# A change to a kernel

A Trainium2 kernel in Tile. Each change is traced through the code before it is run; then its result is given, and at the end why.

## The inputs

From the reference program:

~~~python
D_MODEL = 1024
BATCH = 1
SEQ = 2048
DEPTH = 1
CHUNK = 64
MEM_LEN = 256
FOX_HEADS = 8
FOX_HEAD_DIM = 64
FOX_WIDTH = FOX_HEADS * FOX_HEAD_DIM
POOL_WIDTH = D_MODEL - FOX_WIDTH
POOL_WINDOWS = (2, 4, 8, 16)
POOL_GROUPS = len(POOL_WINDOWS)
POOL_GROUP_DIM = POOL_WIDTH // POOL_GROUPS
IN_COLS = 3 * FOX_WIDTH + POOL_WIDTH + FOX_HEADS
MEM_HEADS = 4
MEM_HEAD_DIM = 128
MEM_WIDTH = MEM_HEADS * MEM_HEAD_DIM
D_FF = ((-(-8 * D_MODEL // 3) + 255) // 256) * 256
Q_BLOCK = 128
EPS = 1e-6
kernel_name = "fox_pool_hybrid_encoder"
_drawn_inputs = setup_inputs
def setup_inputs(seed: int = 0) -> dict:
    key = jax.random.key(seed)
    ks = jax.random.split(key, 24)
    f32 = jnp.float32
    D = D_MODEL
    def nrm(k, shape, fan_in):
        return jax.random.normal(k, shape, f32) * (fan_in ** -0.5)
    def gain(k, shape):
        return 1.0 + 0.05 * jax.random.normal(k, shape, f32)
    return {
        "x": jax.random.normal(ks[0], (BATCH, SEQ, D), f32),
        "mem": jax.random.normal(ks[1], (BATCH, MEM_LEN, D), f32),
        "g_mix": gain(ks[2], (DEPTH, D)),
        "w_in": nrm(ks[3], (DEPTH, D, IN_COLS), D),
        "b_forget": 3.0 + 0.5 * jax.random.normal(ks[4], (DEPTH, FOX_HEADS), f32),
        "g_q_fox": gain(ks[5], (DEPTH, FOX_HEAD_DIM)),
        "g_k_fox": gain(ks[6], (DEPTH, FOX_HEAD_DIM)),
        "w_pool": nrm(ks[7], (DEPTH, POOL_GROUPS, POOL_GROUP_DIM, POOL_GROUP_DIM), POOL_GROUP_DIM),
        "pool_scale": gain(ks[8], (DEPTH, POOL_WIDTH)),
        "w_out": nrm(ks[9], (DEPTH, D, D), D),
        "g_mem_q": gain(ks[10], (DEPTH, D)),
        "g_mem_kv": gain(ks[11], (DEPTH, D)),
        "w_mem_q": nrm(ks[12], (DEPTH, D, MEM_WIDTH), D),
        "w_mem_kv": nrm(ks[13], (DEPTH, D, 2 * MEM_WIDTH), D),
        "g_q_mem": gain(ks[14], (DEPTH, MEM_HEAD_DIM)),
        "g_k_mem": gain(ks[15], (DEPTH, MEM_HEAD_DIM)),
        "w_mem_out": nrm(ks[16], (DEPTH, MEM_WIDTH, D), MEM_WIDTH),
        "g_ffn": gain(ks[17], (DEPTH, D)),
        "w_gate_up": nrm(ks[18], (DEPTH, D, 2 * D_FF), D),
        "w_down": nrm(ks[19], (DEPTH, D_FF, D), D_FF),
    }
def setup_inputs(seed=0):
    import zlib
    import numpy as np
    out = dict(_drawn_inputs(seed))
    spreads = {}
    factors = {'g_q_fox': 6.075,
     'g_k_fox': 5.966,
     'g_mem_q': 8.0,
     'g_mem_kv': 8.0,
     'g_q_mem': 8.0,
     'g_k_mem': 8.0,
     'g_ffn': 8.0}
    for name, (base, spread) in spreads.items():
        noise = np.random.default_rng([zlib.crc32(name.encode()), seed]).standard_normal(out[name].shape)
        drawn = base * np.exp(spread * noise) if base else spread * noise
        out[name] = __import__('jax').numpy.asarray(drawn.astype(out[name].dtype))
    for name, factor in factors.items():
        out[name] = (out[name] * factor).astype(out[name].dtype)
    return out
~~~

## The kernel

This version passes the check below. Parts that the changes do not touch are left out, as marked.

~~~python
from contextlib import ExitStack
import concourse.bass as bass
import concourse.tile as tile
from concourse import mybir
from concourse.masks import make_identity
from concourse._compat import with_exitstack
F32 = mybir.dt.float32
F32R = mybir.dt.float32r
AF = mybir.ActivationFunctionType
ALU = mybir.AluOpType
AX = mybir.AxisListType
PSUM = bass.MemoryType.PSUM
DRAM = bass.MemoryType.DRAM
P = 128
S = 2048
D = 1024
KD = D // P
NT = S // P
H = 8
DH = 64
FOXW = H * DH
POOLW = D - FOXW
NG = 4
MEM = 256
MH = 4
MW = MH * P
# ... lines 27 to 30 left out
QKVF = 3 * FOXW + H
ZB = QKVF // 4
@with_exitstack
def block_kernel(ctx: ExitStack, tc: tile.TileContext, x, xT, memT, cols, rows, w_qkvf, w_p, w_pool, w_out,
                 w_mem_q, w_mem_kv, w_mem_out, w_gu, w_down, g_ffn_row, out):
# ... lines 36 to 38 left out
    act, dve, pool, pe, sp = nc.scalar, nc.vector, nc.gpsimd, nc.tensor, nc.sync
    def opened(stack, name, bufs=1, **kw):
        return stack.enter_context(tc.tile_pool(name=name, bufs=bufs, reuse_waits="tile", **kw))
    def f(ap):
        return ap.bitcast(F32)
    def sub_hi(lo, src, hi, eng=None):
        (eng or dve).tensor_tensor(out=lo, in0=src, in1=f(hi), op=ALU.subtract)
    def mm3(ps, st, mv, first, last, goes_on=False):
        (sh, sl), (mh, ml) = st, mv
# ... lines 48 to 50 left out
    def rsqrt(outp, ms, inv_n=None):
        if inv_n is not None:
            pool.tensor_scalar(out=ms, in0=ms, scalar1=inv_n, scalar2=EPS, op0=ALU.mult, op1=ALU.add)
        else:
            pool.tensor_scalar(out=ms, in0=ms, scalar1=EPS, scalar2=None, op0=ALU.add)
        n = ms.shape[-1]
        pool.tensor_tensor(out=outp, in0=ms, in1=mhalf[:, :n], op=ALU.pow)
    cst = opened(ctx, "cst")
    dr = opened(ctx, "dr", space=DRAM)
# ... lines 60 to 62 left out
    sp.dma_start(rowt[:], rows.partition_broadcast(P))
    g_mix, g_mem_q, g_mem_kv = (colt[:, 8 * i:8 * i + 8] for i in range(3))
    pscale, gq_mem, gk_mem = colt[:, 24:28], colt[:, 28:29], colt[:, 29:30]
    gqf, gkf, bfor = rowt[:, 0:64], rowt[:, 64:128], rowt[:, 128:136]
    pinv = rowt[:, 136:200].rearrange("p (g t) -> p g t", g=NG)
# ... lines 68 to 73 left out
    gffn = cst.tile([P, KD], F32, name="gffn")
    sp.dma_start(gffn[:], g_ffn_row.rearrange("(k p) -> p k", p=P))
    mhalf = cst.tile([P, 16], F32, name="mhalf")
    pool.memset(mhalf[:], -0.5)
    gqs = cst.tile([P, 2, DH], F32, name="gqs")
    dve.tensor_scalar(out=gqs[:, 0, :], in0=gqf, scalar1=-(DH ** -0.5), scalar2=None, op0=ALU.mult)
    dve.tensor_copy(gqs[:, 1, :], gkf)
    gqm = cst.tile([P, 1], F32, name="gqm")
# ... lines 82 to 88 stand in the diff
    mkvd = dr.tile([4, P, 1024], F32, name="mkvd")
    catT = [dr.tile([FOXW, 512], F32, name=f"catT{n}") for n in range(4)]
    poolT = [dr.tile([POOLW, 512], F32, name=f"poolT{n}") for n in range(4)]
    osum = {f"t{n}": dr.tile([P, 4, 512], F32, name=f"wo_t{n}") for n in range(1, 5)}
    h1d = [dr.tile([P, D], F32, name=f"h1d{n}") for n in range(NT)]
    h2d = [dr.tile([P, D], F32, name=f"h2d{n}") for n in range(NT)]
    xTk = xT.rearrange("(k p) t -> p k t", p=P)
    B = 256
    hps = ExitStack()
    hpa = opened(hps, "hpa")
    def slab(n, pl=None, dt=F32):
        n = ("qs", "kh", "kl", "cb")[n]
        return (pl or hpa).tile([P, S], dt, tag=n, name=n, bufs=1)
    pd = [dr.tile([P, NG, 512], F32, name=f"pd{n}") for n in range(4)]
    rstdd = [dr.tile([P, 4], F32, name=f"rstdd{n}") for n in range(4)]
    xstack, lstack = ExitStack(), ExitStack()
    zp = opened(lstack, "zp")
    jp = opened(lstack, "jp")
    xp = opened(xstack, "xp", side="right")
    class Slots:
        def __init__(self, pl, shape, name, n):
            self.pl, self.shape, self.name = pl, shape, name
            self.free = list(range(n))
        def take(self, dt):
            n = self.free.pop(0)
# ... lines 114 to 125 stand in the diff
        while len(xlow) > 4:
            xsl.free.append(xlow.pop(0))
        tiles = []
        for q in qs:
            n, raw = xsl.take(F32)
            sp.dma_start(raw[:], src[:, 2 * q:2 * q + 2, b * B:(b + 1) * B])
            tiles.append((n, raw))
        return tiles
    def x_split(tiles, part=None, qs=range(4)):
        for q in qs:
            n, raw = tiles[q]
            hi = xp.tile([P, 2, B], F32R, tag="xhi", name="xhi", bufs=8)
            act.copy(hi[:], raw[:])
            if part is not None:
                sq = part.v if q == 0 else zp.tile([P, 4, P], F32, tag="st", name="sq", bufs=4)[:].rearrange("p a c -> p (a c)")
                act.activation(sq.rearrange("p (a t) -> p a t", a=2), raw[:], AF.Square, scale=1.0 / 32.0)
                if q:
                    pool.tensor_tensor(out=part.v, in0=part.v, in1=sq, op=ALU.add)
            m, lo = xsl.take(F32R)
            sub_hi(lo[:], raw[:], hi[:])
            xsl.free.append(n)
            xlow.append(m)
            tiles[q] = hi, lo
    def x_part(tiles, k):
        return tuple(t_[:, k % 2] for t_ in tiles[k // 2])
    def x_parts(tiles):
        return tuple(zip(*(x_part(tiles, k) for k in range(KD))))
    def split_gain(hi, lo, raw, gain):
        act.activation(hi, raw, AF.Copy, scale=gain)
        dve.scalar_tensor_tensor(out=lo, in0=raw, scalar=gain, in1=f(hi), op0=ALU.mult, op1=ALU.subtract)
    def split(hi, lo, raw, gain=None, eng=None):
        if gain is None:
            act.copy(hi, raw)
            sub_hi(lo, raw, hi, eng)
        else:
            split_gain(hi, lo, raw, gain)
    tt = lambda o, a_, b_, op, e_=dve: e_.tensor_tensor(out=o, in0=a_, in1=b_, op=op)
    cdr = cd[:].rearrange("(h i) t -> h (i t)", h=H)
    def load_values(h):
# ... lines 165 to 181 stand in the diff
        was = ExitStack()
# ... lines 183 to 191 stand in the diff
        THIRDS = [slice(n * QKVF // 3, (n + 1) * QKVF // 3) for n in range(3)]
        def load_w_in(k):
            if k < KD - 1:
                w_raw[k] = wsl.take(F32)
                sp.dma_start(w_raw[k][1][:], w_qkvf[k * P:(k + 1) * P, :])
            else:
# ... lines 198 to 200 left out
        def split_w_in(k):
            whi[k] = wa.tile([P, QKVF], F32R, tag=f"wh{k}", name=f"wh{k}", bufs=1)
            wlo[k] = wsl.take(F32R)[1]
            if k < KD - 1:
                split(whi[k][:], wlo[k][:], w_raw[k][1][:], g_mix[:, k:k + 1])
                wsl.free.append(w_raw[k][0])
            else:
                for s, cs in zip(w_raw[k], THIRDS):
                    split(whi[k][:, cs], wlo[k][:, cs], s.t[:, :cs.stop - cs.start], g_mix[:, k:k + 1])
                    s.free()
# ... lines 211 to 213 left out
        def split_w_p(k):
            split(wph[k], wpl[k], wp_raw[k].v, g_mix[:, k:k + 1])
            wp_raw[k].free()
        def project_p(hs, ls, zs, ks, gs=range(NG)):
            per = NG // len(zs)
            for k, g in ([(k, g) for k in ks for g in range(NG)] if per == 1 else
                         [(k, g) for g in gs for k in ks]):
                mm3(zs[g // per][:, g % per], (wph[k][:, g * P:(g + 1) * P], wpl[k][:, g * P:(g + 1) * P]),
                    (hs[k], ls[k]), k == 0, k == KD - 1)
        msx2 = small([P, NT, 2], "msx2")
        msx = small([P, NT], "msx")
        rows_in = {}
        def load_rows(i):
            rows_in[i] = [Slot() for _ in range(2)]
            for a, s in enumerate(rows_in[i]):
                sp.dma_start(s.v, x[i * P:(i + 1) * P, a * TB:(a + 1) * TB])
        def square_rows(i):
            for a, s in enumerate(rows_in.pop(i)):
                act.activation(s.v, s.v, AF.Square, scale=1.0 / 32.0, accum_out=msx2[:, i, a:a + 1])
                s.free()
        def row_stats(T):
            qs_ = slice(4 * T, 4 * T + 4)
            tt(msx[:, qs_], msx2[:, qs_, 0], msx2[:, qs_, 1], ALU.add, pool)
            rsqrt(rstd[:, qs_], msx[:, qs_])
            sp.dma_start(rstdd[T][:], rstd[:, qs_])
        NB = S // B
        places = [slab(n, dt=F32R) for n in range(4)]
        for k in range(KD):
            wph[k], wpl[k] = (places[2 * c + k // 4][:, k % 4 * 512:(k % 4 + 1) * 512] for c in range(2))
        def keep_p(b, zs, i):
            st = stage("pst")
            st2 = st[:].rearrange("p a c -> p (a c)").rearrange("p (a c) -> p a c", a=2)
            if len(zs) == NG:
# ... lines 247 to 251 left out
        xt = []
        for q in range(4):
            xt += x_load(0, qs=(q,))
# ... lines 255 to 257 left out
        zs = [zpp.tile([P, 2, B], F32, tag="z", name="zp", bufs=4) for _ in range(NG)]
        for k in range(KD):
            if k % 2 == 0:
                x_split(xt, qs=(k // 2,))
            split_w_p(k)
            project_p(*x_parts([xt[k // 2]] * 4), zs, (k,))
        load_w_in(0)
        x_split(nxt_raw)
        stores = [keep_p(0, zs, i) for i in range(2)]
        xt = nxt_raw
        for b in range(1, NB):
            hs, ls = x_parts(xt)
            nxt_raw = x_load((b + 1) % NB)
            load_w_in(b)
            for s_ in stores:
                s_()
            zs = [zpp.tile([P, 2, B], F32, tag="z", name="zp", bufs=4) for _ in range(2)]
            if b >= 2:
                load_rows(b - 2)
            project_p(hs, ls, zs, range(KD), (0, 1))
            split_w_in(b - 1)
            x_split(nxt_raw)
            stores = [keep_p(b, zs, 0)]
            project_p(hs, ls, zs, range(KD), (2, 3))
            if b >= 2:
                square_rows(b - 2)
            stores.append(keep_p(b, zs, 1))
            xt = nxt_raw
        split_w_in(NB - 1)
        row_stats(0)
        for s_ in stores:
            s_()
        def project(i, j, hs, ls, ns):
            zps = {n: zpp.tile([P, ZB], F32, tag="z", name="zps", bufs=4) for n in ns}
            ts = slice(j * P, (j + 1) * P)
            for n in ns:
                sl = slice(n * ZB, (n + 1) * ZB)
                for k in range(KD):
                    mm3(zps[n][:], (hs[k][:, ts], ls[k][:, ts]), (whi[k][:, sl], wlo[k][:, sl]), k == 0, k == KD - 1)
            return zps
        def scaled(i, zps):
            z = slab(i % 2)
            for n in zps:
                act.activation(z[:, n * ZB:(n + 1) * ZB], zps[n][:], AF.Copy, scale=rstd[:, i:i + 1])
            return z
        def normed_heads(i, z):
            vq = slab(3)
            vr = vq[:, :1024].bitcast(F32R).rearrange("p (h a d) -> p h a d", h=H, a=2)
            zv = z[:, 1024:1536].rearrange("p (h d) -> p h d", h=H)
            act.copy(vr[:, :, 0, :], zv)
            sub_hi(vr[:, :, 1, :], zv, vr[:, :, 0, :])
            sp.dma_start(vd[:, :, i, :].rearrange("h p c -> p h c"), vq[:, :1024].rearrange("p (h c) -> p h c", h=H))
            dve.tensor_tensor(out=fl[:, :, i], in0=z[:, 1536:1544], in1=bfor, op=ALU.add)
            qn = vq[:, 1024:]
            qf = qn.rearrange("p (h d) -> p h d", d=DH)
            act.activation(qn, z[:, :1024], AF.Square, scale=0.125)
            ms = small([P, 2 * H], "zms", 2)
            dve.tensor_reduce(out=ms[:], in_=qf, axis=AX.X, op=ALU.add)
            rq = small([P, 2 * H], "zrq", 2)
            rsqrt(rq[:], ms[:])
            return z, qn, rq
        def split_heads(z, qn, rq):
            qf = qn.rearrange("p (h d) -> p h d", d=DH)
            qa = qn.rearrange("p (a h d) -> p a h d", a=2, h=H)
            dve.tensor_tensor(out=qf, in0=z[:, :1024].rearrange("p (h d) -> p h d", d=DH),
                              in1=rq[:].unsqueeze(2).to_broadcast([P, 2 * H, DH]), op=ALU.mult)
            dve.tensor_tensor(out=qa, in0=qa, in1=gqs[:].unsqueeze(2).to_broadcast([P, 2, H, DH]),
                               op=ALU.mult)
            zr = slab(2, dt=F32R)[:].rearrange("p (h a d) -> p h a d", h=2 * H, a=2)
            act.copy(zr[:, :, 0, :], qf)
            sub_hi(zr[:, :, 1, :], qf, zr[:, :, 0, :])
            return zr
        def to_heads(i, zr, qs):
            for q in qs:
                st = stage("st")
                tp = tpp.tile([P, 4, P], F32, tag="tp", name="tp", bufs=3)
                for e in range(4):
# ... lines 335 to 341 stand in the diff
            sp.dma_start(raw.v.rearrange("p (g c) -> p g c", g=NG), w_pool.rearrange("g c d -> c g d"))
            wpool.extend(Slot(F32R) for _ in range(2))
            split(wpool[0].v, wpool[1].v, raw.v)
            raw.free()
        def window_load(g, T):
            if g == 0:
                rbs[T] = Slot()
                sp.dma_start(rbs[T].v, rstdd[T].rearrange("t q -> (t q)").partition_broadcast(P))
            s = Slot()
            sp.dma_start(s.t[:, HIS:], pd[T][:, g])
            return s
        quad = lambda v: v.rearrange("p (k c) -> p k c", k=4)
        def window(g, T, s):
            pT = s.t
            tt(quad(pT[:, HIS:]), quad(pT[:, HIS:]), rbs[T].v.rearrange("p (t q) -> p q t", q=4), ALU.mult)
            if g == NG - 1:
                rbs.pop(T).free()
            if T == 0:
                dve.memset(pT[:, :HIS], 0.0)
            else:
                dve.tensor_copy(pT[:, :HIS], tails[g][:])
            if T < NTB - 1:
                dve.tensor_copy(tails[g][:], pT[:, TB:])
            cur = s
            for st in range(g + 1):
                sh = 1 << st
                lead = 2 * sh - 1
                nx = Slot()
                tt(nx.t[:, lead:], cur.t[:, lead:], cur.t[:, lead - sh:HIS + TB - sh], ALU.add)
                if cur is not s:
                    cur.free()
                cur = nx
            if T == 0:
                fix = small([P, HIS], "fix")
                tt(fix[:], cur.t[:, HIS:2 * HIS], pinv[:, g], ALU.mult)
                tt(fix[:], fix[:], pT[:, HIS:2 * HIS], ALU.subtract)
            mixed = pT[:, HIS:]
            dve.scalar_tensor_tensor(out=mixed, in0=cur.t[:, HIS:], scalar=1.0 / (2 << g), in1=mixed,
                                     op0=ALU.mult, op1=ALU.subtract)
            if T == 0:
                dve.tensor_copy(pT[:, HIS:2 * HIS], fix[:])
            cur.free()
            mh, ml = Slot(F32R), Slot(F32R)
            split(mh.v, ml.v, mixed)
            s.free()
            return mh, ml
        def pooled(g, T, mx):
            ps = one_bank()
            gs = slice(g * P, (g + 1) * P)
            mm3(ps[:], (wpool[0].v[:, gs], wpool[1].v[:, gs]), tuple(m.v for m in mx), True, True)
            for m in mx:
                m.free()
            po = Slot()
            def rest():
                act.activation(po.v, ps[:], AF.Copy, scale=pscale[:, g:g + 1])
                pool.dma_start(poolT[T][g * P:(g + 1) * P, :], po.v)
                po.free()
            return rest
        def out_sums_load(n):
            k, cs = n // 2, slice(n % 2 * B, (n % 2 + 1) * B)
            r = [Slot() for _ in range(3)]
            for c in range(2):
                r0 = c * FOXW + k * P
                sp.dma_start(r[c].v.rearrange("p (a c) -> p a c", a=2),
                             w_out[r0:r0 + P, :].rearrange("p (a c) -> p a c", a=2)[:, :, cs])
            return r
        def out_sums(n, r):
            k, cs = n // 2, slice(n % 2 * B, (n % 2 + 1) * B)
            b11, b12 = r[0].v[:, :B], r[0].v[:, B:]
            b21, b22 = r[1].v[:, :B], r[1].v[:, B:]
            t3 = r[2].v[:, :B]
            tt(t3, b22, b12, ALU.subtract)
            tt(b12, b12, b11, ALU.subtract)
            tt(b22, b22, b12, ALU.subtract)
            tt(b21, b21, b22, ALU.subtract)
            for nm, v in (("t3", t3), ("t1", b12), ("t2", b22), ("t4", b21)):
                pool.dma_start(osum[nm][:, k, cs], v)
            for s in r:
                s.free()
        def cumulated():
            HN = H * NT
            sa, sb = Slot(), Slot()
            cp = [sa.t[:, n * HN:(n + 1) * HN] for n in range(4)] + [sb.t[:, :HN]]
            utri, e, mn = cp[:3]
            tots, car = (t_.rearrange("p (h i) -> p h i", h=H) for t_ in cp[3:])
            pool.affine_select(out=utri, in_=ones[:], pattern=[[1, P]], compare_op=ALU.is_ge, fill=0.0, base=0,
                               channel_multiplier=-1)
            pool.memset(cp[4], 0.0)
            yield
            flv = fl[:].rearrange("p h i -> p (h i)")
            dve.tensor_scalar(out=mn, in0=flv, scalar1=0.0, scalar2=None, op0=ALU.min)
            dve.scalar_tensor_tensor(out=e, in0=mn, scalar=2.0, in1=flv, op0=ALU.mult, op1=ALU.subtract)
            act.activation(e, e, AF.Exp)
            act.activation(e, e, AF.Ln, bias=ones[:, 0:1], scale=1.0)
            yield
            dve.tensor_tensor(out=e, in0=mn, in1=e, op=ALU.subtract)
            yield
            tot = one_bank()
            pe.matmul(tot[:, :HN], lhsT=ones[:], rhs=e, start=True, stop=True)
            dve.tensor_copy(cp[3], tot[:, :HN])
            for i in range(1, NT):
                pool.tensor_tensor(out=car[:, :, i:i + 1], in0=car[:, :, i - 1:i], in1=tots[:, :, i - 1:i], op=ALU.add)
            yield
            loc = one_bank()
            pe.matmul(loc[:, :HN], lhsT=utri, rhs=e, start=True, stop=True)
            dve.tensor_tensor(out=e, in0=loc[:, :HN], in1=cp[4], op=ALU.add)
            yield
            ctp = one_bank()
            pe.transpose(ctp[:, :P], e, ident[:])
            dve.tensor_copy(mn, ctp[:, :P])
# ... lines 452 to 476 stand in the diff
                if k == 0:
                    kvb[a, m] = zpp.tile([P, MW], F32, tag="z", name=f"kv{m}{a}", bufs=4)
# ... lines 479 to 489 stand in the diff
            for j in range(2):
# ... lines 491 to 543 stand in the diff
            for c in range(2):
                pe.matmul(ssp[:, m:m + 1], lhsT=mpart.v[:, c * B + m * P:c * B + (m + 1) * P], rhs=ones[:, 0:1], start=c == 0,
# ... lines 546 to 573 stand in the diff
        mks, msk = ([Slot() for _ in range(2)] for _ in range(2))
        heads_of = lambda v: v.rearrange("p (h d) -> p h d", h=MH)
        for m in range(2):
            act.activation(mks[m].v, kvb[0, m][:], AF.Copy, scale=mr[:, m:m + 1])
# ... lines 578 to 584 stand in the diff
        for m in range(2):
            ms = small([P, MH], "mkms", 2)
            dve.tensor_reduce(out=ms[:], in_=heads_of(msk[m].v), axis=AX.X, op=ALU.add)
            rk.append(small([P, MH], "mkr", 2))
            rsqrt(rk[m][:], ms[:], 1.0 / P)
        split_kv(12)
        kv(10)
        split_kv(13)
        kv(11)
        for m in range(2):
            tt(heads_of(mks[m].v), heads_of(mks[m].v), rk[m][:].unsqueeze(2).to_broadcast([P, MH, P]), ALU.mult)
        split_kv(14)
        kv(12)
        split_kv(15)
        kv(13)
        mkv = [kvp.tile([P, 1024], F32R, name=f"mkv{n}") for n in range(4)]
        mkh, mkl = (t_[:].rearrange("p (h m) -> p h m", h=MH) for t_ in mkv[:2])
        mvh, mvl = (t_[:].rearrange("p (m c) -> p m c", m=2) for t_ in mkv[2:])
        for m in range(2):
# ... lines 604 to 606 left out
            ms_ = slice(m * P, (m + 1) * P)
            split_gain(mkh[:, :, ms_], mkl[:, :, ms_], tp[:], gk_mem)
        for n in range(14, 16):
            kv(n)
        for n in range(2):
            pool.dma_start(mkvd[n], f(mkv[n][:]))
        for m in range(2):
# ... lines 614 to 627 stand in the diff
        sp.dma_start(raw, src[i // 4][:, i % 4 * P:(i % 4 + 1) * P].rearrange("(k p) t -> p k t", p=P))
    def load_first_pair():
        v = hp.tile([P, NT, P], F32R, tag="v", name="v", bufs=2)
        raw = [f(v[:, 4 * n:4 * n + 4]) for n in range(2)]
        lo = hp.tile([P, 4, P], F32R, tag="cm", name="x12l", bufs=3)
        hi = hp.tile([P, 4, P], F32R, tag="cm", name="x12h", bufs=3)
# ... lines 634 to 636 left out
        first_pair["x12"] = hi[:], lo[:]
        return raw
    def split_first_pair(raw):
        first_pair["raw"] = [r.rearrange("p k t -> p (k t)") for r in raw]
        for r, nm in zip(raw, ("x11", "x12")):
            hi, lo = first_pair[nm]
            act.copy(hi, r)
# ... lines 644 to 651 stand in the diff
        aps = opened(c0, "aps", space=PSUM)
        due = []
        def later(n, fn):
            due.append([n, fn])
        def tick():
            for e_ in due:
# ... lines 658 to 661 left out
        def score_items(unit):
            h, b = unit["u"]
            qs, kh, kl, cb, v = unit["head"]
            unit["l"] = l = tpool.tile([P, 4, 2], F32, tag="l", name="l", bufs=4)
            pool.memset(l[:], 0.0)
            unit["rows"] = []
            for q in range(4):
# ... lines 669 to 671 left out
                unit["rows"].append(s)
                cm = hp.tile([P, 512], F32, tag="cm", name="cm", bufs=3)
                w_ = (q + 1) * P
                pool.affine_select(out=cm[:, :w_], in_=cb[:, 512 * b:512 * b + w_], pattern=[[-1, w_]],
                                   compare_op=ALU.is_ge, fill=BIG, base=q * P, channel_multiplier=1)
                mx = tpool.tile([P, 5], F32, tag="mx", name="mx", bufs=8)
                for c in range(b + 1):
                    w = min(512, n - 512 * c)
                    wn = max(256, w)
                    cs = slice(512 * c, 512 * c + w)
                    ps = sps.tile([P, 512], F32, tag="s", name="sps", bufs=3)
                    for a, kk in enumerate((kh, kl)):
                        pe.matmul(ps[:, :wn], lhsT=qs[:, i * P:(i + 1) * P], rhs=kk[:, 512 * c:512 * c + wn],
                                  start=(a == 0), stop=(a == 1))
                    dve.tensor_tensor_reduce(out=s[:, cs], in0=ps[:, :w], in1=(cm[:, :w] if c == b else cb[:, cs]),
                                             scale=1.0, scalar=BIG, op0=ALU.add, op1=ALU.min, accum_out=mx[:, c:c + 1])
                    if c == b:
                        ng = mx[:, 4:5] if b else mx[:, 0:1]
                        if b:
                            later(3, lambda mx=mx, ng=ng: dve.tensor_reduce(out=ng, in_=mx[:, :b + 1], axis=AX.X,
                                                                             op=ALU.min))
                        def expo(s=s, l=l, q=q, ng=ng, n=n, g=0):
                            w2 = min(1024, n - 1024 * g)
                            sl = slice(1024 * g, 1024 * g + w2)
# ... lines 696 to 725 left out
        def value_items(unit):
# ... lines 727 to 743 left out
            for j in range(nk):
# ... lines 745 to 749 left out
                ph = tpool.tile([P, 512], F32R, tag="ph", name="ph", bufs=5)
                pl = tpool.tile([P, 512], F32R, tag="pl", name="pl", bufs=5)
                if qa < q0:
                    for t_ in (ph, pl):
                        pool.memset(f(t_[:, qa * P:q0 * P]), 0.0)
                sl = slice(q0 * P, 512)
                nchunk[0] += 1
                lag = LAG
                if nchunk[0] % SHARE == 0 and 0 < j < nk - 4:
                    lag += 2
                    pf = tpool.tile([P, 512], F32, tag="pf", name="pf", bufs=2)
                    act.copy(pf[:], tp[:])
                    pool.tensor_tensor(out=ph[:], in0=pf[:], in1=ones[:, 0:1].to_broadcast([P, 512]), op=ALU.mult)
                    sub_hi(pl[:], pf[:], ph[:], pool)
                else:
                    act.copy(ph[:, sl], tp[:, sl])
                    sub_hi(pl[:, sl], tp[:, sl], ph[:, sl])
                wait.append([lag, (j, qa, ph, pl)])
# ... lines 768 to 773 left out
        heads = {0: (*head0, v0)}
        units = [dict(u=(h, b)) for h in range(H) for b in range(NT // 4)]
        def halves(pl):
            t_ = [slab(n, pl, F32R) for n in range(4)]
            return [(t_[n // 4][:, n % 4 * 512:(n % 4 + 1) * 512], t_[2 + n // 4][:, n % 4 * 512:(n % 4 + 1) * 512])
                        for n in range(8)]
        def load_out_quarters():
            parts = halves(hpa)
            for n, (hi, lo) in enumerate(parts):
                ob[("b11", "b21")[n // 4], n % 4] = hi, lo
                def load(n=n, hi=hi, lo=lo):
                    raw = spool.tile([P, 512], F32, tag="s0", name="wor", bufs=4)
                    sp.dma_start(raw[:], w_out[n * P:(n + 1) * P, :512])
                    later(14, lambda: split(hi, lo, raw[:], eng=pool))
                later(4 + 4 * n, load)
        def load_out_sums():
            parts = halves(hpb)
            for c in range(4):
                nm = ("t2", "t1")[c // 2]
                raw = spool.tile([P, 1024], F32, tag="s1", name="wos", bufs=4)
                sp.dma_start(raw[:].rearrange("p (k c) -> p k c", k=2), osum[nm][:, 2 * (c % 2):2 * (c % 2) + 2])
                for n in range(2 * c, 2 * c + 2):
                    ob[nm, n % 4] = hi, lo = parts[n]
                    later(11 + 3 * n, lambda hi=hi, lo=lo, v=raw[:, n % 2 * 512:(n % 2 + 1) * 512]: split(hi, lo, v))
# ... lines 798 to 804 stand in the diff
                elif h + 1 == H and b == 3:
                    load_out_quarters()
                un["head"] = heads[h]
                yield from score_items(un)
            raw = load_first_pair()
            later(9, lambda: split_first_pair(raw))
# ... lines 811 to 814 left out
        with in_order(EN.DVE, EN.Activation, EN.SP):
            sg, vg = all_scores(), all_values()
            lead, more = 0, True
            while True:
                if more and lead < LEAD:
                    n = next(sg, None)
                    more = n is not None
                    lead += more
                else:
                    n = next(vg, None)
                    if n is None:
# ... lines 826 to 830 left out
    def turn(bank, src, n, hi, lo, gain=None):
        for q in range(0, n, 4):
# ... lines 833 to 835 left out
            if gain is None:
                act.copy(hi(q), tp[:])
                sub_hi(lo(q), tp[:], hi(q))
            else:
                act.activation(hi(q), tp[:], AF.Copy, scale=gain)
                dve.scalar_tensor_tensor(out=lo(q), in0=tp[:], scalar=gain, in1=f(hi(q)), op0=ALU.mult,
                                         op1=ALU.subtract)
    FT = 512
    hTd = [dr.tile([KD, P, FT], F32, name=f"hTd{n}") for n in range(S // FT)]
    actd = [[dr.tile([P, FT], F32, name=f"act{t}b{n}") for n in range(S // FT)] for t in range(NF)]
    SLABS = ("s2", "s1", "x11", "x12")
    NK = NF // 2
    wsum = [{f"t{n}": dr.tile([P, FT], F32, name=f"wt{n}k{k}") for n in range(1, 5)} for k in range(NK)]
    act_sum = [[{f"s{n}": dr.tile([P, FT], F32, name=f"as{n}k{k}p{p_}") for n in range(1, 5)} for k in range(NK)]
               for p_ in range(2)]
    late_d = {op: [dr.tile([P, FT], F32, name=f"{op}d{j}") for j in range(4)] for op in ("s3", "s4")}
    ops = {}
    def slab_op(op):
        n = SLABS.index(op)
        hi, lo = (slab(2 * (n % 2) + c, (hpa, hpb)[n // 2], F32R) for c in range(2))
        ops[op] = [(hi[:, j * FT:(j + 1) * FT], lo[:, j * FT:(j + 1) * FT]) for j in range(4)]
    def token_ops(ps_, j, raw, names, eng=dve):
# ... lines 858 to 895 left out
        raw = pl.tile([P, KD, 2, P], F32, tag=tag, name="graw", bufs=2 if tag == "v" else 1)
# ... lines 897 to 944 left out
    def tile_place(i, pl):
        h1s[i] = (f(pair_place(7)[:]).rearrange("p a c -> p (a c)") if i % 6 == 2 else
                  pl.tile([P, D], F32, tag=f"h1{i % 6}", name="h1", bufs=1)[:])
# ... lines 948 to 958 left out
    def transposed(src, n, hi, lo, gain=None, bank=tp_bank):
# ... lines 960 to 1131 left out
    with mstack, ExitStack() as c0:
# ... lines 1133 to 1141 left out
        def weights_tm(pm, pTh, pTl, j):
            ts = slice(j * P, (j + 1) * P)
# ... lines 1144 to 1158 left out
        def mem_out(i, h1, mo, a):
            ts = slice((i % 2) * P, (i % 2 + 1) * P)
            as_ = slice(a * 512, (a + 1) * 512)
# ... lines 1162 to 1188 left out
        with in_order(EN.SP):
            pts, mod, wm = {}, {}, {}
# ... lines 1191 to 1193 left out
            for n in range(2, NT + 1):
# ... lines 1195 to 1215 left out
                if 0 <= i < NT:
                    if i % 2 == 0:
                        pts[i // 2] = [ptp.tile([P, MH, 2, B], F32R, tag=t, name=t, bufs=1) for t in ("pTh", "pTl")]
# ... lines 1219 to 1235 left out
                        wm[h, a] = hi, lo = [w4.tile([P, 512], F32R, name=f"wm{h}{a}{c}") for c in "hl"]
# ... lines 1237 to 1250 left out
            head = weight_ops(head_raw)
# ... lines 1252 to 1254 left out
    with hps, ExitStack() as c0:
# ... lines 1256 to 1316 left out
        def gate_up(ps_, between, follow, head, turned=0):
# ... lines 1318 to 1372 left out
        def down(ps_, between):
# ... lines 1374 to 1377 left out
            as_ = lambda nm: lambda k: act_sum[ps_][k][nm][:]
# ... lines 1379 to 1384 left out
            for n, (xs, wsrc, banks, begins, to) in enumerate(products):
# ... lines 1386 to 1399 left out
                def take(j, fresh):
                    o = outs[to][j]
                    dve.tensor_tensor(out=o, in0=ps[j], in1=o, op=ALU.add)
                    if not fresh or to == "21":
                        rows_, cs = place(j)
                        pool.dma_start(out[rows_, cs], o)
# ... lines 1406 to 1487 left out
def kernel(**inputs):
# ... lines 1489 to 1492 left out
    for name, a in _laid_out(inputs).items():
        arrays[f"in_{name}_dram"] = a
        args.append(nc.dram_tensor(f"in_{name}_dram", a.shape, mybir.dt.from_np(a.dtype), kind="ExternalInput").ap())
    args.append(nc.dram_tensor("out_0_dram", (S, D), F32, kind="ExternalOutput").ap())
# ... lines 1497 to 1500 left out
~~~

## The check

Each version is built for the chip and then run in the instruction-level simulator with its race detector on. The run must end, and the outputs must be finite and agree with the reference within bounds. A version can fail by a data race, a semaphore race, a deadlock, NaN or inf, wrong values, a read of memory that it has not written, or a refusal by the build. The simulator fills memory that was never written with NaN and refuses most reads of bytes that still belong to an earlier tile. Tile gives a tile its slot at its first write; tiles of one tag take their slots in the order in which the code first writes them, while other ready work may be reordered; a deadlock over slots is found when the kernel is built. The race detector takes semaphore waits and drains, with what follows from them, as order. Queue order serves between TensorE's matmuls and transposes, except in the row-tile case below; on another engine it does not order a compute instruction's write after an earlier compute instruction's read, whatever the distance. It also counts as data races, when nothing orders them, two engines on one PSUM bank and 32-partition quadrant, reads included; two matmuls from different row tiles of one tiling mode into one bank and quadrant; and two Pool instructions in which different Q7 cores both read or both write the same 16 partitions, the cores being counted from each operand's start partition. A wait on an engine's compute instruction covers its earlier compute instructions. Most reads of SBUF or PSUM bytes last written under another tensor's name are refused, padding included.

## Change 1, to the kernel above

~~~diff
--- before.py
+++ after.py
@@ -82,7 +82,7 @@
     dve.tensor_scalar(out=gqm[:], in0=gq_mem, scalar1=P ** -0.5, scalar2=None, op0=ALU.mult)
     rstd = cst.tile([P, NT], F32, name="rstd")
     fl = cst.tile([P, H, NT], F32, name="fl")
-    qkT = [dr.tile([4, P, S], F32, name=f"qkT{n}") for n in range(2 * H // 4)]
+    qkT = [[dr.tile([4, P, 512], F32, name=f"qkT{n}t{t}") for t in range(4)] for n in range(2 * H // 4)]
     vd = dr.tile([H, P, NT, P], F32, name="vd")
     cd = dr.tile([P, P], F32, name="cd")
     ld = [dr.tile([P, 4], F32, name=f"ld{n}") for n in range(4 * H)]
@@ -114,12 +114,14 @@
             return n, self.pl.tile(self.shape, dt, tag=f"{self.name}{n}", name=f"{self.name}{n}", bufs=1)
     HIS, TB, NTB = 16, 512, 4
     jsl = Slots(jp, [P, TB + HIS], "jl", 14)
+    jobs_in = [jsl]
     class Slot:
         def __init__(self, dt=F32):
-            self.n, self.t = jsl.take(dt)
+            self.of = jobs_in[0]
+            self.n, self.t = self.of.take(dt)
             self.v = self.t[:, :TB]
         def free(self):
-            jsl.free.append(self.n)
+            self.of.free.append(self.n)
     xsl = Slots(xp, [P, 2, B], "xl", 9)
     xlow = []
     def x_load(b, src=xTk, qs=range(4)):
@@ -165,17 +167,23 @@
         v = hp.tile([P, NT, P], F32R, tag="v", name="v", bufs=2)
         sp.dma_start(f(v[:]), vd[h])
         return v
-    def load_head(h, pl, queue=sp):
+    def load_head_part(h, head, n):
+        qs, kh, kl, cb = head
+        m, ts = h % 4, slice(512 * n, 512 * (n + 1))
+        sp.dma_start(f(qs[:, ts]), qkT[h // 4][n][m])
+        for a in range(2):
+            as_ = slice(a * DH, (a + 1) * DH)
+            sp.dma_start(f(kh[as_, ts]), qkT[2 + h // 4][n][m, :DH])
+            sp.dma_start(f(kl[as_, ts]), qkT[2 + h // 4][n][m, DH:])
+    def load_gates(h, cb):
+        sp.dma_start(cb[:], cdr[h].partition_broadcast(P))
+    def load_head(h, pl, parts=range(4)):
         qs, kh, kl = (slab(n, pl, F32R) for n in range(3))
         cb = slab(3, pl)
-        for lo, hi in ((0, 512), (512, 1536), (1536, S)) if h == 0 else ((0, S),):
-            ts = slice(lo, hi)
-            queue.dma_start(f(qs[:, ts]), qkT[h // 4][h % 4, :, ts])
-            for a in range(2):
-                as_ = slice(a * DH, (a + 1) * DH)
-                queue.dma_start(f(kh[as_, ts]), qkT[2 + h // 4][h % 4, :DH, ts])
-                queue.dma_start(f(kl[as_, ts]), qkT[2 + h // 4][h % 4, DH:, ts])
-            queue.dma_start(cb[:, ts], cdr[h, ts].partition_broadcast(P))
+        for n in parts:
+            load_head_part(h, (qs, kh, kl, cb), n)
+        if len(parts) == 4:
+            load_gates(h, cb)
         return qs, kh, kl, cb
     head0 = []
     with xstack, in_order(EN.DVE, EN.Activation, EN.Pool, EN.SP):
@@ -183,9 +191,10 @@
         wa = opened(was, "wa", side="right")
         tpp = opened(xstack, "tpp", space=PSUM)
         zpp = opened(xstack, "zpp", space=PSUM)
-        small = lambda shape, tag, bufs=1: zp.tile(shape, F32, tag=tag, name=tag, bufs=bufs)
+        here = [zp]
+        small = lambda shape, tag, bufs=1: here[0].tile(shape, F32, tag=tag, name=tag, bufs=bufs)
         one_bank = lambda: tpp.tile([P, 512], F32, tag="ss", name="ss", bufs=1)
-        stage = lambda name: zp.tile([P, 4, P], F32, tag="st", name=name, bufs=4)
+        stage = lambda name: here[0].tile([P, 4, P], F32, tag="st", name=name, bufs=4 if here[0] is zp else 3)
         whi, wlo, w_raw = [None] * KD, [None] * KD, [None] * KD
         wph, wpl, wp_raw = [None] * KD, [None] * KD, [None] * KD
         wsl = Slots(wa, [P, QKVF], "wl", KD)
@@ -335,7 +344,7 @@
                     pe.transpose(tp[:, e, :].bitcast(F32R),
                                  zr[:, 4 * q + e].rearrange("p a d -> p (a d)"), identr[:])
                 act.copy(st[:], tp[:])
-                sp.dma_start(qkT[q][:, :, i * P:(i + 1) * P].rearrange("h p t -> p h t"), st[:])
+                sp.dma_start(qkT[q][i // 4][:, :, i % 4 * P:(i % 4 + 1) * P].rearrange("h p t -> p h t"), st[:])
         wpool, rbs, tails = [], {}, [small([P, HIS], f"tail{g}") for g in range(NG)]
         def pool_weights():
             raw = Slot()
@@ -452,25 +461,24 @@
             sp.dma_start(cd[:], mn)
             yield
         kvraw, kvw, kvb = {}, {}, {}
-        EARLY = 3
+        EARLY = 8
         def load_kv(n):
             a, k = divmod(n, KD)
             s = Slot() if n < EARLY else None
-            kvraw[n] = v = s.v if s else kvp.tile([P, MW], F32, tag="kr", name="kr", bufs=8)[:]
-            kvraw[n, "s"] = s
-            sp.dma_start(v, w_mem_kv[k * P:(k + 1) * P, a * MW:(a + 1) * MW])
+            kvraw[n] = s, s.v if s else kvp.tile([P, MW], F32, tag="kr", name="kr", bufs=8)[:]
+            sp.dma_start(kvraw[n][1], w_mem_kv[k * P:(k + 1) * P, a * MW:(a + 1) * MW])
         def split_kv(n):
             k = n % KD
-            if n < EARLY:
+            s, raw = kvraw.pop(n)
+            if n < 2:
                 hl = [Slot(F32R) for _ in range(2)]
-                kvw[n] = tuple(s.v for s in hl)
-                kvraw[n, "hl"] = hl
+                kvw[n] = tuple(h_.v for h_ in hl)
             else:
                 t_ = kvp.tile([P, 2, MW], F32R, tag="kw", name="kw", bufs=8)
                 kvw[n] = t_[:, 0], t_[:, 1]
-            split(*kvw[n], kvraw[n], g_mem_kv[:, k:k + 1])
-            if n < EARLY:
-                kvraw[n, "s"].free()
+            split(*kvw[n], raw, g_mem_kv[:, k:k + 1])
+            if s:
+                s.free()
         def kv(n):
             a, k = divmod(n, KD)
             for m in range(2):
@@ -479,11 +487,11 @@
                 mh, ml = x_part(xt, k)
                 ms_ = slice(m * P, (m + 1) * P)
                 mm3(kvb[a, m][:], (mh[:, ms_], ml[:, ms_]), kvw[n], k == 0, k == KD - 1)
-            for s in kvraw.pop((n, "hl"), ()):
-                s.free()
         xt = nxt_raw
-        zr, st_, mx, po, jobs = None, None, None, None, {}
+        zr, st_, mxs, jobs = None, None, [], {}
         pool_weights()
+        sums_at = (0, 1, 2, 3, 4, 9, 10, 11)
+        averages = lambda i: [i] if i < 6 else [2 * i - 6, 2 * i - 5] if i < 8 else [i + 2] if i < 14 else []
         pts = {0: window_load(0, 0)}
         for b in range(NB):
             hs, ls = x_parts(xt)
@@ -491,53 +499,65 @@
                 i = 2 * b + j
                 if j == 0:
                     xt = x_load(b + 1) if b + 1 < NB else x_load(0, memT.rearrange("(k p) m -> p k m", p=P))
-                if i + 1 < NT:
-                    pts[i + 1] = window_load((i + 1) % NG, (i + 1) // NG)
+                for w in averages(i + 1):
+                    pts[w] = window_load(w % NG, w // NG)
                 if i < 10:
                     load_rows(i + 6)
                 if i >= 12:
-                    for n in {12: (0,), 13: (1,), 14: (2,)}.get(i, ()):
+                    for n in {14: range(3), 15: range(3, EARLY)}.get(i, ()):
                         load_kv(n)
-                elif i % 3 != 2:
-                    jobs["sums"] = out_sums_load(i - i // 3 - 0)
+                elif i in sums_at:
+                    jobs["sums"] = out_sums_load(sums_at.index(i))
+                print("AT", 'zps = project(', i, nc.get_next_instruction_name())
                 zps = project(i, j, hs, ls, range(1))
                 if i > 1:
                     to_heads(i - 2, zr, (3,))
-                if mx is not None:
-                    po = pooled((i - 1) % NG, (i - 1) // NG, mx)
-                zps.update(project(i, j, hs, ls, range(1, 4)))
-                mx = window(i % NG, i // NG, pts.pop(i))
-                if po is not None:
+                pos = []
+                for n in range(1, 4):
+                    if mxs:
+                        for po in pos:
+                            po()
+                        w, m = mxs.pop(0)
+                        pos = [pooled(w % NG, w // NG, m)]
+                    zps.update(project(i, j, hs, ls, range(n, n + 1)))
+                print("AT", 'mxs = [(w, win', i, nc.get_next_instruction_name())
+                mxs = [(w, window(w % NG, w // NG, pts.pop(w))) for w in averages(i)]
+                for po in pos:
                     po()
                 if i < 10:
                     square_rows(i + 6)
-                if i >= 13:
-                    split_kv(i - 13)
                 if i > 0:
+                    print("AT", 'zr = split_hea', i, nc.get_next_instruction_name())
                     zr = split_heads(*st_)
+                if i == NT - 1:
+                    split_kv(0)
+                    split_kv(1)
                 if "sums" in jobs:
-                    out_sums(i - i // 3, jobs.pop("sums"))
+                    print("AT", 'out_sums(sums_', i, nc.get_next_instruction_name())
+                    out_sums(sums_at.index(i), jobs.pop("sums"))
                 if i in (1, 5, 9):
                     row_stats((i + 6) // 4)
                 if i == NT - 1:
                     was.close()
                     kvp = opened(xstack, "kvp", side="right")
-                    for n in range(EARLY, EARLY + 8):
-                        load_kv(n)
+                print("AT", 'z = scaled(i, ', i, nc.get_next_instruction_name())
                 z = scaled(i, zps)
                 if i > 0:
-                    to_heads(i - 1, zr, range(3))
-                st_ = normed_heads(i, z)
+                    to_heads(i - 1, zr, range(3 if i < NT - 1 else 4))
+                if i < NT - 1:
+                    st_ = normed_heads(i, z)
                 if j == 0:
                     if b + 1 < NB:
+                        print("AT", 'x_split(xt)', i, nc.get_next_instruction_name())
                         x_split(xt)
                     else:
                         mpart = Slot()
                         x_split(xt, mpart)
-        cum = cumulated()
-        next(cum)
-        kv(0)
-        to_heads(NT - 2, zr, (3,))
+        here[0] = kvp
+        jobs_in[0] = Slots(kvp, [P, TB + HIS], "kl", 6)
+        print("AT kv0", nc.get_next_instruction_name()); kv(0)
+        split_kv(2)
+        split_kv(3)
         kv(1)
         ssp = one_bank()
         for m in range(2):
@@ -546,28 +566,32 @@
                           stop=c == 1)
         mms, mr = small([P, 2], "mms"), small([P, 2], "mr")
         dve.tensor_copy(mms[:], ssp[:, :2])
+        rsqrt(mr[:], mms[:])
+        st_ = normed_heads(NT - 1, z)
+        for n in range(4, EARLY):
+            split_kv(n)
+        lstack.close()
+        hpb = opened(hps, "hpb")
+        hpa, hpb = hpb, hpa
+        for n in range(EARLY, 2 * KD):
+            load_kv(n)
+        head0.extend(load_head(0, hpa, range(3)))
+        cum = cumulated()
+        next(cum)
+        next(cum)
         kv(2)
-        po = pooled(NG - 1, NTB - 1, mx)
-        po()
-        rsqrt(mr[:], mms[:])
+        kv(3)
+        split_kv(8)
         next(cum)
-        for n in range(3, 6):
-            split_kv(n)
+        kv(4)
+        print("AT", 'zr = split_hea', i, nc.get_next_instruction_name())
+        zr = split_heads(*st_)
         next(cum)
-        kv(3)
-        split_kv(6)
-        zr = split_heads(*st_)
-        for n in range(EARLY + 8, 2 * KD):
-            load_kv(n)
-        kv(4)
-        next(cum)
-        split_kv(7)
         kv(5)
-        split_kv(8)
+        split_kv(9)
         kv(6)
-        split_kv(9)
+        split_kv(10)
         kv(7)
-        split_kv(10)
         to_heads(NT - 1, zr, range(4))
         next(cum)
         kv(8)
@@ -578,7 +602,8 @@
         for m in range(2):
             act.activation(msk[m].v, mks[m].v, AF.Square)
         next(cum)
-        head0.extend(load_head(0, hpa))
+        load_gates(0, head0[3])
+        load_head_part(0, head0, 3)
         split_kv(11)
         kv(9)
         rk = []
@@ -614,14 +639,12 @@
             split_gain(mvh[:, m], mvl[:, m], kvb[1, m][:], mr[:, m:m + 1])
         for n in range(2, 4):
             pool.dma_start(mkvd[n], f(mkv[n][:]))
-        lstack.close()
         hp = opened(hps, "hp")
         v0 = load_values(0)
     LEAD, LAG = 22, 3
     EX, X2, INV = 7, 2, 2
     BACK, SCALE = 22, 12
     SHARE = 8
-    hpb = opened(hps, "hpb")
     ob, first_pair = {}, {}
     pair_tiles = lambda p_: (8 * (p_ // 4) + p_ % 4, 8 * (p_ // 4) + p_ % 4 + 4)
     def load_part(raw, src, i):
@@ -644,8 +667,8 @@
             sub_hi(lo, r, hi)
             first_pair[nm] = tuple(t_.rearrange("p k t -> p (k t)") for t_ in (hi, lo))
     with ExitStack() as c0:
+        tpool = opened(c0, "tpool")
         spool = opened(c0, "spool")
-        tpool = opened(c0, "tpool")
         tpool.tile([P, 96], F32, name="pad")
         sps = opened(c0, "sps", space=PSUM)
         tps = opened(c0, "tps", space=PSUM)
@@ -798,7 +821,7 @@
         def all_scores():
             for un in units:
                 h, b = un["u"]
-                if b == 1 and h + 1 < H:
+                if b == (1 if h else 2) and h + 1 < H:
                     heads[h + 1] = load_head(h + 1, (hpa, hpb)[(h + 1) % 2])
                 if b == 3 and h + 1 < H:
                     heads[h + 1] += (load_values(h + 1),)
~~~

### Trace

1. The hunks in diff order.
 - `qkT` becomes four DRAM tiles of 512 tokens per group.
 - `Slot` remembers its allocator through `jobs_in`.
 - `load_head` is split into `load_head_part` and `load_gates`, all on the SP queue.
 - `small` and `stage` take their pool from `here[0]`; `stage` has 3 buffers once that pool is `kvp`.
 - `to_heads` stores to `qkT[q][i // 4]`.
 - `EARLY` goes from 3 to 8; raw key/value slices 0 to 7 use slots, and only n < 2 keep their split in slots.
 - The token loop gains `sums_at` and `averages`, up to two windows per trip, and prints.
 - The tail swaps `here` and `jobs_in`, closes `lstack` early, opens `hpb`, swaps `hpa` and `hpb`, and loads three parts of head 0 before the last split of heads.
 - `load_gates` and part 3 follow later; `tpool` and `spool` swap places; head 1 loads at b == 2.

2. `qkT` indices. Token tile i lands in tile i // 4, columns i % 4 * 128. For i = 0 that is tile 0, columns 0 to 127; for i = 6, tile 1, columns 256 to 383; for i = 15, tile 3, columns 384 to 511. `load_head_part` reads tile n whole into columns 512n to 512n + 511. The shapes [128, 512] and [64, 512] match. Parts 0 to 2 need i up to 11, and those are stored inside the loop, group 3 of tile 11 at i = 13 by `to_heads(i - 2, zr, (3,))`. That matches.

3. Slots of `jsl`, 14 of them. Does `self.free.pop(0)` ever meet an empty list?
 - `pool_weights` leaves 2 held; window 0 with its `rbs` takes 2, so 10 are free.
 - i = 0: window 1 leaves 9, rows 7, sums 4. The window chain goes down to 2, then `s.free()` gives 3; rows and sums return 5, so 8 are free.
 - i = 1: 7, 5, 2; `pooled` gives two back and takes one, 3; the window falls to 1; the end is 8.
 - i = 6: it starts at 7. Windows 8 and 9 and an `rbs` leave 4, rows 2, `pooled` 3; the two windows never go below 1; the end is 5.
 - i = 9: window 12 with `rbs` leaves 6, rows 4, sums 1, then `pooled` 2, and `rbs.pop(T).free()` for window 11 gives 3.
 The list never runs empty in these trips.

4. Operands of the moved windows. `averages` gives 6 → 6, 7; 7 → 8, 9; 8 → 10; 9 → 11; 10 → 12; 13 → 15. Each window runs once and in order, so the `tails` order holds. Who writes `rstdd[T]` before `window_load` reads it at g == 0?
 - T = 1: window 4 is loaded at i = 3; `row_stats(1)` ran at i = 1.
 - T = 2: window 8 is loaded at i = 6; `row_stats(2)` ran at i = 5.
 - T = 3: at i = 9 the top of the trip runs `for w in averages(i + 1)`, which is `averages(10)` = [12], and `window_load(0, 3)` issues `sp.dma_start(rbs[T].v, rstdd[T]...)`. `row_stats((i + 6) // 4)` with 15 // 4 = 3 comes near the end of the same trip, after `square_rows(15)`.
 So the read of `rstdd[3]` stands in the code before its only write. Nothing in this kernel makes the read depend on a write traced later. Rows 15 are not even loaded at that point. This is a fault. If the build lets it through, the simulator meets never-written DRAM; if Tile holds the read until the tile has a slot, SP, listed in `in_order`, stands before the writing DMA.

5. Lifetimes at `lstack.close()`. Slots for `kvw[0]` and `kvw[1]` are in `jp`, and `kv(0)` and `kv(1)` precede the close. `split_kv(4..7)` precede it as well, and `mpart` is read by the `ssp` matmuls before it. `mms` and `mr` come from `kvp` since `here[0] = kvp`. Those closures hold.

6. `cumulated` has six stages. The `next(cum)` calls come twice, then after `split_kv(8)`, after `split_heads`, after `to_heads`, and before `load_gates`. The sixth performs `sp.dma_start(cd[:], mn)`, so the read of `cdr[0]` follows its write.

7. The swap `hpa, hpb = hpb, hpa`. `slab` does `(pl or hpa).tile([P, S], dt, tag=n, name=n, bufs=1)` and reads the variable `hpa` at each call. Who asks for a slab without a pool after the swap? `normed_heads(NT - 1, z)` runs before it and takes `slab(3)` of the old pool. `zr = split_heads(*st_)` runs after it, and its `slab(2, dt=F32R)` therefore comes from the new pool, tag "kl", with one buffer.

8. The same tag was already taken there: `head0.extend(load_head(0, hpa, range(3)))` comes after the swap and allocates "qs", "kh", "kl", "cb" in the new pool. Its "kl" is first written by the part 0 load, before `split_heads` writes `zr`. Could the order be turned round? No: tiles of one tag are first written in code order.

9. The cycle.
 - `zr` waits for the single "kl" slot, so for the release of head 0's `kl`, which depends on all its accessors.
 - Those include `load_head_part(0, head0, 3)`, which writes `kl` columns 1536 to 2047, and later the score matmuls `for a, kk in enumerate((kh, kl))`.
 - The part 3 load reads `qkT[2][3]`, which `to_heads(NT - 1, zr, range(4))` writes from `zr`.
 So `zr` needs `kl` released, `kl` needs part 3, and part 3 needs `zr`. No schedule breaks it, and the build looks for slot deadlocks. In the earlier version `load_head(0, hpa)` came after the last `to_heads`, so `zr` was released first.

10. Remaining places. `load_head(h + 1, ...)` alternates pools consistently with head 0 in `hpa`. The `tpool` and `spool` swap alters placement only. The space of `kvp` cannot be formed, because the pool sizes around it are not all printed. The prints emit no computation; whether reading the next instruction's name has an effect, the Trainium skill does not say.

11. Weighing. Two faults are certain: the cycle over the "kl" slot, and `rstdd[3]` read before its write. The cycle is found while the kernel is built, ahead of any simulated read. The early read becomes a never-written read only if a build is reached. The forecast is a deadlock over slots at the last `split_heads`, with a read of unwritten memory as the second possibility. The prints are aids to locating instructions; the version still means to compute the full result.

Verdict before the run: it deadlocks (chance of passing: 3 in 100).

### Result

The version deadlocked.

~~~text
DeadlockException: Deadlock detected!
Tile kl_4790 (needed by I-4791, InstTensorCopy from kernel.py::336) is waiting for a slot of tag 'kl' (without tag= or offset=, a tile's tag is its name) of pool 'hpb' (bufs=1); all of that tag's slots are held by kl_4740.
If the tiles on a line above must be live at the same time, raise bufs= for their tag or give some of them another tag.
  line 1520, in kernel: with tile.TileContext(nc) as tc:
~~~

## Trying a fix

Steps 7 to 9 found it: kl_4790 is the last `zr`, kl_4740 is head 0's `kl`, both in `hpb` (bufs=1) after the swap. `zr` must keep the old pool. Step 4's early read of `rstdd[3]` also needs its load after `row_stats`.

~~~diff
--- before.py
+++ after.py
@@ -326,5 +326,5 @@
             rsqrt(rq[:], ms[:])
             return z, qn, rq
-        def split_heads(z, qn, rq):
+        def split_heads(z, qn, rq, pl=hpa):
             qf = qn.rearrange("p (h d) -> p h d", d=DH)
             qa = qn.rearrange("p (a h d) -> p a h d", a=2, h=H)
@@ -333,5 +333,5 @@
             dve.tensor_tensor(out=qa, in0=qa, in1=gqs[:].unsqueeze(2).to_broadcast([P, 2, H, DH]),
                                op=ALU.mult)
-            zr = slab(2, dt=F32R)[:].rearrange("p (h a d) -> p h a d", h=2 * H, a=2)
+            zr = slab(2, pl, F32R)[:].rearrange("p (h a d) -> p h a d", h=2 * H, a=2)
             act.copy(zr[:, :, 0, :], qf)
             sub_hi(zr[:, :, 1, :], qf, zr[:, :, 0, :])
@@ -500,6 +500,4 @@
                 if j == 0:
                     xt = x_load(b + 1) if b + 1 < NB else x_load(0, memT.rearrange("(k p) m -> p k m", p=P))
-                for w in averages(i + 1):
-                    pts[w] = window_load(w % NG, w // NG)
                 if i < 10:
                     load_rows(i + 6)
@@ -538,4 +536,6 @@
                 if i in (1, 5, 9):
                     row_stats((i + 6) // 4)
+                for w in averages(i + 1):
+                    pts[w] = window_load(w % NG, w // NG)
                 if i == NT - 1:
                     was.close()
~~~

The default `pl=hpa` is bound before the swap, so the last `zr` reuses the slot of tile 14's `zr`, and head 0 keeps its own. `rstdd[3]` is now written in trip 9 before window 12 loads it. Window slots are taken after that trip's rows and sums are freed, so `jsl` holds no more than before. What remains is a fault that the deadlock hid, such as a race in the tail or in left-out lines. Chance of passing: 77 in 100.

The patched version passed the check.

The run confirms that both edits together pass; it is no run on a chip. The patch cures both faults. The second was never run alone, so the move of the window loads is not proven by itself. The move is wider than the fault: each load in the loop now stands late in its trip, behind `project` and `window` in the code, though only window 12 needed that. The prints remain.

## Why change 1 failed

A tag with `bufs=1` has one slot, and a later tile gets it only when the holder is released, which depends on all of the holder's accesses, also those that the code writes later. A holder whose remaining access needs data from the waiting tile therefore never lets go. Before change 1, `load_head(0, hpa)` stood after the last `to_heads`, so `zr` was finished with when head 0 asked for the slot.

The second fault's rule is that a DRAM read takes what the code wrote before it; a write traced later cannot serve it. Window 12 was formerly loaded at the top of trip 11, two trips after `row_stats(3)` in trip 9, so the write of `rstdd[3]` stood before its read in the code.

On a chip. The build stops while the instructions are being ordered, so no program exists and nothing reaches a chip.

The trace in hindsight. The forecast was right, and by the real cause: steps 7 to 9 hold. The slot counts of step 3 recount as 8, 8 and 5 free after trips 0, 1 and 6.

Step 4's second fault is real in the code, but its effect was not run: the deadlock stopped the build first, and the patched version no longer has the early read.

Step 10 left the space sum open because it rests on left-out lines; the patched version passed, so the pools fit.

To carry over. When a change rebinds a pool variable or moves a load earlier, list every later helper that reads that variable when called, and check whether it takes a tag whose slots are all held by tiles with accesses still to come. It deadlocks if those accesses need the new tile's data, or must follow its instructions in an engine's kept order. For a load moved earlier, check also that the write of what it reads still stands before it.
